# A change to a kernel

A Trainium2 kernel in Tile for eight cores. Each change is traced through the code before it is run; then its result is given, and at the end why.

## The inputs

From the reference program:

~~~python
D_MODEL = 1024
BATCH = 1
SEQ = 256
DEPTH = 2
N_A_LAYERS = DEPTH // 2
N_B_LAYERS = DEPTH - N_A_LAYERS
D_FF = 4 * D_MODEL
NORM_EPS = 1e-6
CHUNK = 128
SGU_WIDTH = D_MODEL
SGU_GROUPS = 8
SGU_GROUP_DIM = SGU_WIDTH // SGU_GROUPS
N_HEADS = 16
N_KV_HEADS = 4
HEADS_PER_GROUP = N_HEADS // N_KV_HEADS
HEAD_DIM = D_MODEL // N_HEADS
CMP_BLOCK = 32
CMP_STRIDE = 16
CMP_HIDDEN = 4 * HEAD_DIM
SEL_BLOCK = 64
N_SELECT = 16
WINDOW = 512
Q_BLOCK = 16
N_BRANCH = 3
FORCE_SCORE = 1e4
kernel_name = 'yoco_gmlp_nsa_hybrid'
_drawn_inputs = setup_float32
def setup_float32(seed: int = 0) -> dict:
    key = jax.random.key(0)
    ks = jax.random.split(key, 32)
    f32 = jnp.float32
    D = D_MODEL
    n = lambda k, shape, s: jax.random.normal(k, shape, f32) * s
    HD = N_HEADS * HEAD_DIM
    return {
        'x': n(ks[0], (BATCH, SEQ, D), 1.0),
        'c': n(ks[1], (BATCH, D), 1.0),
        'ada_w': n(ks[2], (DEPTH, D, 6 * D), D ** -0.5),
        'ada_b': n(ks[3], (DEPTH, 6 * D), 0.05),
        'norm_g': 1.0 + n(ks[4], (DEPTH, 4, D), 0.1),
        'a_w_in': n(ks[5], (N_A_LAYERS, D, 2 * SGU_WIDTH), D ** -0.5),
        'a_ln_g': 1.0 + n(ks[6], (N_A_LAYERS, SGU_WIDTH), 0.1),
        'a_ln_b': n(ks[7], (N_A_LAYERS, SGU_WIDTH), 0.05),
        'a_w_s': n(ks[8], (N_A_LAYERS, SGU_GROUPS, CHUNK, CHUNK), CHUNK ** -0.5),
        'a_b_s': 1.0 + n(ks[9], (N_A_LAYERS, SGU_GROUPS, CHUNK), 0.1),
        'a_w_out': n(ks[10], (N_A_LAYERS, SGU_WIDTH, D), SGU_WIDTH ** -0.5),
        'kv_ada_w': n(ks[11], (D, 2 * D), D ** -0.5),
        'kv_ada_b': n(ks[12], (2 * D,), 0.05),
        'kv_norm_g': 1.0 + n(ks[13], (D,), 0.1),
        'kv_w': n(ks[14], (D, 2 * N_BRANCH * N_KV_HEADS * HEAD_DIM), D ** -0.5),
        'cmp_pos': n(ks[15], (2, CMP_BLOCK, HEAD_DIM), 0.5),
        'cmp_w1': n(ks[16], (2, CMP_BLOCK * HEAD_DIM, CMP_HIDDEN), (CMP_BLOCK * HEAD_DIM) ** -0.5),
        'cmp_b1': n(ks[17], (2, CMP_HIDDEN), 0.05),
        'cmp_w2': n(ks[18], (2, CMP_HIDDEN, HEAD_DIM), CMP_HIDDEN ** -0.5),
        'cmp_b2': n(ks[19], (2, HEAD_DIM), 0.05),
        'b_w_in': n(ks[20], (N_B_LAYERS, D, HD + N_BRANCH * N_HEADS), D ** -0.5),
        'b_w_out': n(ks[21], (N_B_LAYERS, HD, D), HD ** -0.5),
        'ff_w_in': n(ks[22], (DEPTH, D, D_FF), D ** -0.5),
        'ff_w_out': n(ks[23], (DEPTH, D_FF, D), D_FF ** -0.5),
    }
def setup_float32(seed=0):
    import zlib
    import numpy as np
    out = dict(_drawn_inputs(seed))
    spreads = {}
    factors = {'a_ln_b': 3.981, 'cmp_b1': 6.759, 'cmp_b2': 3.673}
    for name, (base, spread) in spreads.items():
        noise = np.random.default_rng([zlib.crc32(name.encode()), seed]).standard_normal(out[name].shape)
        drawn = base * np.exp(spread * noise) if base else spread * noise
        out[name] = __import__('jax').numpy.asarray(drawn.astype(out[name].dtype))
    for name, factor in factors.items():
        out[name] = (out[name] * factor).astype(out[name].dtype)
    return out
def setup_inputs():
    return {k: jnp.asarray(v).astype(jnp.bfloat16) for k, v in setup_float32(0).items()}
~~~

## The kernel

This version passes the check below.

~~~python
import math
from concourse import mybir
from concourse.replica_groups import (
    PhysicalAddress,
    get_dma_mask_from_physical,
    logical_to_physical_core_id,
)
import concourse.bass as bass
AF = mybir.ActivationFunctionType
ALU = mybir.AluOpType
AX = mybir.AxisListType
BF = mybir.dt.bfloat16
F32 = mybir.dt.float32
GROUPS = [list(range(8))]
ALL = ("core_a", "core_b", "hbm")
EPS = 1e-6
NEG = -1e30
def input_shard_spec():
    return {
        "c": (None, ALL),
        "ada_w": (None, ALL, None),
        "kv_ada_w": (ALL, None),
        "a_ln_g": (None, ALL),
        "a_ln_b": (None, ALL),
        "a_w_s": (None, ALL, None, None),
        "a_b_s": (None, ALL, None),
        "a_w_out": (None, ALL, None),
        "b_w_out": (None, ALL, None),
        "ff_w_in": (None, None, ALL),
        "ff_w_out": (None, ALL, None),
        "cmp_pos": ("hbm", None, None),
        "cmp_w1": ("hbm", None, None),
        "cmp_b1": ("hbm", None),
        "cmp_w2": ("hbm", None, None),
        "cmp_b2": ("hbm", None),
    }
def kernel(tc, ins, outs):
    nc = tc.nc
    out = outs[0]
    V, S, G, T = nc.vector, nc.scalar, nc.gpsimd, nc.tensor
    vpid = nc.vector.partition_id()
    with tc.sbuf_pool(name="w", bufs=1) as wp, tc.sbuf_pool(name="a", bufs=1) as sp, \
            tc.sbuf_pool(name="big", bufs=2) as bp, \
            tc.psum_pool(name="ps", bufs=5) as pa, tc.psum_pool(name="pt", bufs=2) as pb, \
            tc.psum_pool(name="pw", bufs=1) as pw, tc.manual_schedule():
        def sb(name, shape, dt=BF):
            return sp.tile(shape, dt, name=name)
        def big(name, shape, dt=BF):
            return bp.tile(shape, dt, name=name)
        def acc(shape, dt=F32):
            return pa.tile(shape, dt, name="acc")
        def acc2(shape, dt=F32):
            return pb.tile(shape, dt, name="tp")
        def after(i, dep):
            if dep is not None:
                tc.add_manual_dep(i.ins, dep.ins.name, mybir.DependencyInfo(
                    mybir.DependencyClass.Sync, mybir.DependencyReason.DATA), reason="paced load")
        def dma(dst, src, dep=None, eng=None):
            after((eng or nc.sync).dma_start(out=dst, in_=src), dep)
        def wt(name, shape, dt=BF):
            return wp.tile(shape, dt, name=name)
        def coll(outs_, n):
            return tc.collective(replica_groups=GROUPS, shared_outs=outs_, sems=n)
        c_sb = wt("c_sb", [128, 1])
        dma(c_sb[:], ins["c"].rearrange("o p -> p o"))
        ada0 = wt("ada0", [128, 6144])
        dma(ada0[:, 0:1024], ins["ada_w"][0, :, 0:1024], eng=nc.scalar)
        S.preload_act_table_set("natural_log_exp_and_others")
        dma(ada0[:, 1024:2048], ins["ada_w"][0, :, 1024:2048])
        xa = wt("xa", [128, 2, 1024])
        dma(xa[:, 0], ins["x"][0, 0:128, :])
        dma(xa[:, 1], ins["x"][0, 128:256, :])
        vrow = wt("vrow", [23, 1024])
        dma(vrow[0:8], ins["norm_g"].rearrange("l q d -> (l q) d"), eng=nc.scalar)
        dma(vrow[8:20], ins["ada_b"].rearrange("l (q d) -> (l q) d", d=1024), eng=nc.scalar)
        pid = nc.sync.partition_id()
        grp = pid // 2
        half = pid % 2
        awin = wt("awin", [128, 8, 256])
        awv = ins["a_w_in"][0].rearrange("(p c) f -> p c f", c=8)
        dma(awin[:, 0:4, 128:256], awv[:, 0:4, bass.ds(1024 + 128 * pid, 128)])
        ones = sb("ones", [128, 256])
        V.memset(ones[:], 1.0)
        zer = sb("zer", [128, 128])
        V.memset(zer[:], 0.0)
        ident = sb("ident", [128, 128])
        G.affine_select(out=ident[:], in_=ones[:, 0:128], pattern=[[-1, 128]], compare_op=ALU.is_equal, fill=0.0,
                        base=0, channel_multiplier=1)
        cmask = sb("cmask", [128, 128])
        cmask2 = sb("cmask2", [128, 2, 256])
        V.memset(cmask2[:], 0.0)
        frow = sb("frow", [128, 512])
        krow = sb("krow", [128, 3, 2, 64])
        vrow_ = sb("vrow_", [128, 128])
        qrow = sb("qrow", [128, 134])
        kc2 = sb("kc2", [128, 2, 16])
        for z in (kc2, frow, krow, vrow_, qrow):
            V.memset(z[:], 0.0)
        xmask = sb("xmask", [128, 2, 16])
        dma(vrow[20:22], ins["kv_ada_b"].rearrange("(q d) -> q d", d=1024), eng=G)
        dma(vrow[22:23], ins["kv_norm_g"].rearrange("(o d) -> o d", o=1), eng=G)
        ws = wt("ws", [128, 128])
        lng = wt("lng", [128, 128])
        lnb = wt("lnb", [1, 128])
        bs = wt("bs", [1, 128])
        epst = sb("epst", [128, 1], F32)
        V.memset(epst[:], EPS)
        le8 = sb("le8", [128, 1], F32)
        V.memset(le8[:], math.log(8.0 * EPS))
        cT = sb("cT", [128, 16])
        V.memset(cT[:], 0.0)
        warm_ps = pw.tile([128, 512], F32, name="warm")
        def warm(n):
            for _ in range(n):
                T.matmul(warm_ps[:, 0:256], lhsT=ones[:, 0:128], rhs=ones[:], start=True, stop=True)
        ce = sb("ce", [128, 1], F32)
        S.activation(ce[:], c_sb[:], AF.Exp, scale=-1.0)
        V.tensor_scalar(out=ce[:], in0=ce[:], scalar1=1.0, scalar2=None, op0=ALU.add)
        V.reciprocal(out=ce[:], in_=ce[:])
        cact16 = sb("cact16", [128, 16])
        V.tensor_tensor(out=cact16[:], in0=ce[:].broadcast_to([128, 16]), in1=c_sb[:].broadcast_to([128, 16]), op=ALU.mult)
        cact = cact16[:, 0:1]
        def mods_mm(name, srcs):
            n = 8 * len(srcs)
            ps = acc2([128, n, 16])
            for i, w in enumerate(srcs):
                if i:
                    warm(2)
                for k in range(8):
                    T.matmul(ps[:, 8 * i + k], lhsT=w[:, k::8], rhs=cact16[:], start=True, stop=True)
            part = sb(name + "p", [128, n], F32)
            ci = V.tensor_copy(out=part[:], in_=ps[:, :, 0])
            ev = sb(name + "e", [128, 8, n], F32)
            return part, ev, ci
        def mods_sum(name, ev, n, biases):
            m = sb(name, [128, n], F32)
            V.tensor_reduce(out=m[:], in_=ev[:].rearrange("p r f -> p f r"), axis=AX.X, op=ALU.add)
            for lo, q0, nq in biases:
                V.tensor_tensor(out=m[:, lo:lo + 8 * nq].rearrange("p (q c) -> p q c", c=8),
                                in0=m[:, lo:lo + 8 * nq].rearrange("p (q c) -> p q c", c=8),
                                in1=vt[:, :, q0:q0 + nq].rearrange("p c q -> p q c"), op=ALU.add)
            return m
        def scale_of(name, sc, q):
            s = sb(name, [128, 8], F32)
            V.scalar_tensor_tensor(out=s[:], in0=sc, scalar=1.0, in1=vt[:, :, q], op0=ALU.add, op1=ALU.mult)
            return s
        def gate_of(name, gm, q):
            s = sb(name, [128, 8], F32)
            V.tensor_tensor(out=s[:], in0=gm, in1=vt[:, :, q], op=ALU.mult)
            return s
        def bcopy(name, src):
            s = sb(name, [128, 8])
            V.tensor_copy(out=s[:], in_=src)
            return s
        def ada(w, q):
            return w[:, 1024 * q:1024 * q + 1024]
        warm(12)
        m0ap, m0ae, ci = mods_mm("m0a", [ada(ada0, 0), ada(ada0, 1)])
        with coll([m0ae[:]], 1) as cc:
            inc = cc.remote_dma_broadcast_einops(m0ae[:], m0ap[:], remote_sem=cc.sems[0], repeat="R p f -> S p R f")
            cc.wait_inc(cc.sems[0], inc, acquire=[m0ae[:]])
        dma(ws[:], ins["a_w_s"][0, 0], eng=G)
        dma(lng[:], ins["a_ln_g"][:, :].broadcast_to([128, 128]), eng=G)
        dma(lnb[:], ins["a_ln_b"][:, :], eng=G)
        dma(bs[:], ins["a_b_s"][0], eng=G)
        G.affine_select(out=cmask[:], in_=zer[:], pattern=[[-1, 128]], compare_op=ALU.is_ge, fill=NEG,
                        base=0, channel_multiplier=1)
        for k in range(2):
            G.affine_select(out=xmask[:, k, :], in_=zer[:, 0:16], pattern=[[-16, 16]], compare_op=ALU.is_ge,
                            fill=NEG, base=128 * k - 31, channel_multiplier=1)
        G.memset(xmask[:, :, 15:16], -1e29)
        dma(awin[:, 4:8, 128:256], awv[:, 4:8, bass.ds(1024 + 128 * pid, 128)], dep=ci)
        dma(awin[:, :, 0:128], awv[:, :, bass.ds(128 * pid, 128)], dep=ci)
        for q in range(2, 6):
            dma(ada0[:, 1024 * q:1024 * q + 1024], ins["ada_w"][0, :, 1024 * q:1024 * q + 1024], dep=ci)
        xtok = wt("xtok", [32, 1024])
        dma(xtok[:], ins["x"][0, bass.ds(32 * pid, 32), :])
        def rstd(dst, src, scale):
            S.activation(dst, src, AF.Ln, bias=epst[0:dst.shape[0], :], scale=scale)
            S.activation(dst, dst, AF.Exp, scale=-0.5)
        ssx = sb("ssx", [128, 2, 2], F32)
        rx = sb("rx", [128, 2], F32)
        xn = sb("xn", [128, 2, 1024])
        scr = sb("scr", [128, 512])
        scr2 = sb("scr2", [128, 512])
        vt = sb("vt", [128, 8, 23])
        warm(3)
        pvt = acc2([128, 8, 24], BF)
        for c in range(8):
            T.transpose(pvt[:, c, 0:23], vrow[:, c::8], ident[0:23, 0:23])
        for k in range(2):
            S.activation(scr[:], xa[:, k, 0:512], AF.Square, accum_out=ssx[:, k, 0:1])
            V.scalar_tensor_tensor(out=scr2[:], in0=xa[:, k, 512:1024], scalar=1.0, in1=xa[:, k, 512:1024],
                                   op0=ALU.mult, op1=ALU.mult, accum_out=ssx[:, k, 1:2])
            V.tensor_tensor(out=rx[:, k:k + 1], in0=ssx[:, k, 0:1], in1=ssx[:, k, 1:2], op=ALU.add)
        V.tensor_copy(out=vt[:], in_=pvt[:, :, 0:23])
        for k in range(2):
            rstd(rx[:, k:k + 1], rx[:, k:k + 1], 1.0 / 1024)
        S.preload_act_table_set("gelu_apprx_tanh_and_others")
        V.tensor_scalar(out=xn[:, 0], in0=xa[:, 0], scalar1=rx[:, 0:1], scalar2=None, op0=ALU.mult)
        V.tensor_scalar(out=xn[:, 1], in0=xa[:, 1], scalar1=rx[:, 1:2], scalar2=None, op0=ALU.mult)
        m0a = mods_sum("m0a", m0ae, 16, [(0, 8, 2)])
        s_0 = scale_of("s_0", m0a[:, 8:16], 0)
        sh_0 = m0a[:, 0:8]
        hT = sb("hT", [128, 8, 256])
        warm(8)
        tps = [acc([128, 2, 256], BF) for _ in range(4)]
        for k in range(2):
            for c in range(8):
                T.transpose(tps[c // 2][:, c % 2, 128 * k:128 * k + 128], xn[:, k, c::8], ident[:])
        for c in range(8):
            tp = tps[c // 2][:, c % 2]
            if c in (4, 5, 7):
                S.activation(hT[:, c], tp, AF.Identity, bias=sh_0[:, c:c + 1], scale=s_0[:, c:c + 1])
            else:
                V.tensor_scalar(out=hT[:, c], in0=tp, scalar1=s_0[:, c:c + 1], scalar2=sh_0[:, c:c + 1],
                                op0=ALU.mult, op1=ALU.add)
        pv = [acc([128, 128]) for _ in range(2)]
        pu = acc([128, 256])
        for c in (0, 1, 2, 4, 3, 5, 6, 7):
            for k in range(2):
                T.matmul(pv[k][:], lhsT=hT[:, c, 128 * k:128 * k + 128], rhs=awin[:, c, 128:256],
                         start=(c == 0), stop=(c == 7))
        for c in range(8):
            T.matmul(pu[:], lhsT=awin[:, c, 0:128], rhs=hT[:, c], start=(c == 0), stop=(c == 7))
        vg = sb("vg", [128, 2, 128], F32)
        st = sb("st", [128, 2, 6], F32)
        for k in range(2):
            S.activation(vg[:, k], pv[k][:], AF.Gelu_apprx_tanh)
            sti = V.bn_stats(out=st[:, k], in_=vg[:, k])
        ste = sb("ste", [128, 8, 12], F32)
        cm = coll([ste[:]], 1)
        cc = cm.__enter__()
        inc = cc.remote_dma_broadcast_einops(ste[:], st[:].rearrange("p k s -> p (k s)"), remote_sem=cc.sems[0],
                                             repeat="R p f -> S p R f")
        uT = sb("uT", [128, 256])
        S.activation(uT[:], pu[:], AF.Gelu_apprx_tanh)
        S.preload_act_table_set("natural_log_exp_and_others")
        cc.wait_inc(cc.sems[0], inc, acquire=[ste[:]])
        cm.__exit__(None, None, None)
        awout = wt("awout", [128, 1024])
        dma(awout[:], ins["a_w_out"][0], dep=sti)
        w1a = wt("w1", [128, 8, 512])
        w2a = wt("w2", [128, 4, 1024])
        def ff_loads(w1, w2, l):
            a = ins["ff_w_in"][l].rearrange("(p c) f -> p c f", c=8)
            b = ins["ff_w_out"][l].rearrange("(c p) f -> p c f", p=128)
            return ([(w1[:, 2 * i:2 * i + 2], a[:, 2 * i:2 * i + 2]) for i in range(4)],
                    [(w2[:, i], b[:, i]) for i in range(4)])
        l1a, l2a = ff_loads(w1a, w2a, 0)
        for d, s_ in l1a:
            dma(d, s_, dep=sti)
        wsm = sb("wsm", [128, 128])
        G.affine_select(out=wsm[:], in_=ws[:], pattern=[[-1, 128]], compare_op=ALU.is_ge, fill=0.0,
                        base=0, channel_multiplier=1)
        for b in range(2):
            V.tensor_copy(out=cmask2[:, b, 128:256], in_=cmask[:])
        vsel = sb("vsel", [128, 8, 16])
        V.memset(vsel[:], 0.0)
        vsel2 = sb("vsel2", [128, 16])
        V.tensor_copy(out=vsel2[:], in_=vsel[:, bass.ds((vpid // 2) * 2, 1), :].rearrange("p o f -> p (o f)"))
        warm(8)
        tpw = acc2([128, 128], BF)
        T.transpose(tpw[:], wsm[:], ident[:])
        wT = sb("wT", [128, 128])
        V.tensor_copy(out=wT[:], in_=tpw[:])
        tpx = acc2([128, 8, 32], BF)
        for c in range(8):
            T.transpose(tpx[:, c], xtok[:, c::8], ident[0:32, 0:32])
        x0 = sb("x0", [128, 8, 32], F32)
        m0bp = sb("m0bp", [128, 24], F32)
        pmo = acc2([128, 24])
        def m0b_mm(qs_):
            for q in qs_:
                for k in range(8):
                    T.matmul(pmo[:, 8 * q + k:8 * q + k + 1], lhsT=ada(ada0, 2 + q)[:, k::8], rhs=cact,
                             start=True, stop=True)
        prs = acc([1, 128])
        T.matmul(prs[:], lhsT=ones[:, 0:1], rhs=wT[:], start=True, stop=True)
        m0b_mm([0, 1])
        rs = sb("rs", [1, 128])
        mv = sb("mv", [128, 2, 2], F32)
        for k in range(2):
            V.bn_aggr(out=mv[:, k], in_=ste[:, :, 6 * k:6 * k + 6])
        V.tensor_copy(out=rs[:], in_=prs[:])
        rv = sb("rv", [128, 2], F32)
        vc = sb("vc", [128, 2, 128])
        wr = sb("wr", [128, 2, 128])
        gm = sb("gm", [128, 256])
        rstd(rv[:], mv[:, :, 1], 1.0)
        pm = [acc([128, 128]) for _ in range(2)]
        for k in range(2):
            T.matmul(pm[k][:], lhsT=lnb[:], rhs=rs[:], start=True, stop=False)
            T.matmul(pm[k][:], lhsT=ones[0:1, 0:128], rhs=bs[:], start=False, stop=False)
        for k in range(2):
            V.scalar_tensor_tensor(out=vc[:, k], in0=vg[:, k], scalar=mv[:, k, 0:1], in1=lng[:],
                                   op0=ALU.subtract, op1=ALU.mult)
        for k in range(2):
            rvi = V.tensor_scalar(out=wr[:, k], in0=wT[:], scalar1=rv[:, k:k + 1], scalar2=None, op0=ALU.mult)
            T.matmul(pm[k][:], lhsT=vc[:, k], rhs=wr[:, k], start=False, stop=True)
        V.tensor_copy(out=x0[:], in_=tpx[:])
        for k in range(2):
            V.tensor_tensor(out=gm[:, 128 * k:128 * k + 128], in0=uT[:, 128 * k:128 * k + 128], in1=pm[k][:],
                            op=ALU.mult)
        m0b_mm([2])
        S.copy(out=m0bp[:], in_=pmo[:])
        warm(3)
        M0 = {}
        m0be = sb("m0be", [128, 8, 24], F32)
        def m0b_fin():
            m0b = mods_sum("m0b", m0be, 24, [(0, 10, 3)])
            M0["sh2"] = bcopy("sh2_0", m0b[:, 8:16])
            M0["g1"] = gate_of("g1_0", m0b[:, 0:8], 1)
            M0["s2"] = scale_of("s2_0", m0b[:, 16:24], 2)
        def rs_stage(name, lhs, rhs, nwarm, early=None, fin=None, late=None, filler=None, tail=None):
            yb = big("yb", [128, 4, 8, 2, 32])
            ye = big("ye", [128, 4, 8, 64])
            n = len(lhs)
            cm = coll([ye[:]] + [x[1][:] for x in (early, late) if x], 6)
            cc = cm.__enter__()
            def exchange(x, i):
                return cc.remote_dma_broadcast_einops(x[1][:], x[0][:], remote_sem=cc.sems[i],
                                                      repeat="R p f -> S p R f")
            if early:
                einc = exchange(early, 5)
            incs = []
            regs = {}
            info = {}
            def mm(j, ks=range(n)):
                if j not in regs:
                    regs[j] = acc([128, 8, 32])
                for k in ks:
                    T.matmul(regs[j][:], lhsT=lhs[k][:, j::8], rhs=rhs[k], start=(k == 0), stop=(k == n - 1))
            def evac(j):
                d = yb[:, j // 2, :, j % 2, :]
                if j % 2 == 0:
                    info["v"] = V.tensor_copy(out=d, in_=regs[j][:])
                else:
                    info["last"] = S.copy(out=d, in_=regs[j][:])
                    incs.append(cc.remote_dma_broadcast_einops(
                        ye[:, j // 2], yb[:, j // 2].rearrange("p s j t -> p s (j t)"), remote_sem=cc.sems[j // 2],
                        rearrange="R p S f -> S p R f"))
            if n > 1:
                for j in range(3):
                    mm(j, range(n - 1))
                for j in range(3):
                    mm(j, [n - 1])
                    evac(j)
            for j in range(3 if n > 1 else 0, 8):
                mm(j)
                evac(j)
            if tail:
                tail(info["last"])
            warm(nwarm)
            if early:
                cc.wait_inc(cc.sems[5], einc, acquire=[early[1][:]])
                fin()
            ys = []
            for q in range(4):
                cc.wait_inc(cc.sems[q], incs[q], acquire=[ye[:, q]])
                if q % 2 == 0:
                    ys.append(acc([128, 4, 32]))
                for r in range(8):
                    T.matmul(ys[-1][:, 2 * (q % 2):2 * (q % 2) + 2, :], lhsT=ident[:],
                             rhs=ye[:, q, r, :], start=(r == 0), stop=(r == 7))
                if filler:
                    filler(q)
                if late and q == 1:
                    late[2]()
                    pinc = exchange(late, 4)
            if late:
                cc.wait_inc(cc.sems[4], pinc, acquire=[late[1][:]])
            cm.__exit__(None, None, None)
            return ys, info
        def bc(t, h):
            return t[:, 4 * h:4 * h + 4].unsqueeze(2).broadcast_to([128, 4, 32])
        def resid(name, ys, gg_fn, xo, e4=None, v_mid=None, pe_mid=None, last=False):
            sq = sb(name + "sq", [128, 8, 32])
            for h in range(2):
                S.activation(sq[:, 4 * h:4 * h + 4], ys[h][:], AF.Square)
            warm(2)
            p = acc2([128, 32])
            if e4 is not None:
                T.matmul(p[:], lhsT=ones[:, 0:128], rhs=e4[:], start=True, stop=False)
            for j in range(8):
                T.matmul(p[:], lhsT=ones[:, 0:128], rhs=sq[:, j, :], start=(j == 0 and e4 is None), stop=(j == 7))
            gg = gg_fn()
            gy = sb(name + "gy", [128, 8, 32], F32)
            for h in range(2):
                V.tensor_tensor(out=gy[:, 4 * h:4 * h + 4], in0=ys[h][:], in1=bc(gg, h), op=ALU.mult)
            r1 = sb(name + "r1", [128, 32], F32)
            if e4 is None:
                S.activation(r1[:], p[:], AF.Ln, bias=epst[:], scale=1.0 / 1024)
            else:
                S.activation(r1[:], p[:], AF.Ln, scale=1.0 / 1024)
            S.activation(r1[:], r1[:], AF.Exp, scale=-0.5)
            if v_mid:
                v_mid()
            if pe_mid:
                pe_mid()
            xs = sb(name + "xs", [128, 8, 32])
            for h in range(2):
                hs = slice(4 * h, 4 * h + 4)
                V.tensor_tensor(out=gy[:, hs], in0=gy[:, hs],
                                in1=r1[:].unsqueeze(1).broadcast_to([128, 4, 32]), op=ALU.mult)
            for h in range(2):
                hs = slice(4 * h, 4 * h + 4)
                li = V.tensor_tensor(out=xs[:, hs], in0=gy[:, hs], in1=xo[:, hs], op=ALU.add)
            if last:
                return xs, li
            return gy, xs, li
        PR = {}
        def gather(name, gy, xs, xo, attn, fold, nwarm, part=None):
            xe = big("xe", [128, 8, 8, 32]) if attn else big("xe", [128, 4, 8, 2, 32])
            rinv = sb(name + "ri", [128, 32])
            rie = sb(name + "rie", [128, 8, 32])
            r2 = sb(name + "r2", [128, 32], F32) if attn else None
            r2e = sb(name + "r2e", [128, 8, 32], F32) if attn else None
            ev = sb(name + "ev", [128, 8, 16], F32) if attn else None
            cm = coll([xe[:], rie[:]] + ([r2e[:], ev[:]] if attn else []), 7 if attn else 5)
            cc = cm.__enter__()
            incs = [0] * 4
            if attn:
                pinc = cc.remote_dma_broadcast_einops(ev[:], part[:], remote_sem=cc.sems[6], repeat="R p f -> S p R f")
                for j in range(8):
                    incs[j // 2] += cc.remote_dma_broadcast_einops(xe[:, j], xs[:, j], remote_sem=cc.sems[j // 2],
                                                                   repeat="R p f -> S p R f")
            else:
                for q in range(4):
                    incs[q] = cc.remote_dma_broadcast_einops(
                        xe[:, q].rearrange("p r j t -> p r (j t)"), xs[:, 2 * q:2 * q + 2].rearrange("p j t -> p (j t)"),
                        remote_sem=cc.sems[q], repeat="R p f -> S p R f")
            sq = sb(name + "sq2", [128, 8, 32])
            S.activation(sq[:], xs[:], AF.Square)
            if attn:
                S.copy(out=krow[0:1], in_=PR["k"][:, 0:192].rearrange("o (u d) -> o u d", u=3).unsqueeze(2)
                       .broadcast_to([1, 3, 2, 64]))
                warm(3)
            p = acc2([128, 32])
            for j in range(8):
                T.matmul(p[:], lhsT=ones[:, 0:128], rhs=sq[:, j, :], start=(j == 0), stop=(j == 7))
            L = sb(name + "L", [128, 32], F32)
            S.activation(L[:], p[:], AF.Ln, bias=epst[:], scale=1.0 / 1024)
            Li = S.activation(rinv[:], L[:], AF.Exp, scale=0.5)
            e4 = None
            if attn:
                S.activation(r2[:], L[:], AF.Exp, scale=-0.5)
            inc = cc.remote_dma_broadcast_einops(rie[:], rinv[:], remote_sem=cc.sems[4], repeat="R p f -> S p R f")
            if attn:
                inc2 = cc.remote_dma_broadcast_einops(r2e[:], r2[:], remote_sem=cc.sems[5], repeat="R p f -> S p R f")
            if attn:
                cc.wait_inc(cc.sems[6], pinc, acquire=[ev[:]])
            for i in range(4):
                cc.wait_inc(cc.sems[i], incs[i], acquire=[xe[:, 2 * i:2 * i + 2] if attn else xe[:, i]])
            cc.wait_inc(cc.sems[4], inc, acquire=[rie[:]])
            if attn:
                cc.wait_inc(cc.sems[5], inc2, acquire=[r2e[:]])
            cm.__exit__(None, None, None)
            row = fold(ev) if attn else fold()
            warm(nwarm)
            if not attn:
                e4 = sb(name + "e4", [128, 32])
                S.activation(e4[:], L[:], AF.Exp, scale=2.0, bias=le8[:])
            xx = sb(name + "x", [128, 8, 32], F32)
            return xe, rie, r2e, e4, xx, row, Li
        def row_mm(w1, sh, js):
            for j in js:
                T.matmul(warm_ps[0:1, :], lhsT=sh[:, j:j + 1], rhs=w1[:, j], start=(j == 0), stop=(j == 7))
        def ff_fold(w1, w1s, s, js):
            for j in js:
                V.tensor_scalar(out=w1s[:, j], in0=w1[:, j], scalar1=s[:, j:j + 1], scalar2=None, op0=ALU.mult)
        def ff_pre(w1, M, l, adal):
            w1s = wt("w1s", [128, 8, 512])
            g2p = sb(f"g2p{l}", [128, 8], F32)
            g2e = sb(f"g2e{l}", [128, 8, 8], F32)
            st_ = {}
            def v_mid():
                ff_fold(w1, w1s, M["s2"], range(3))
            def pe_mid():
                row_mm(w1, M["sh2"], range(8))
                st_["ps"] = acc2([128, 8])
                for k in range(8):
                    T.matmul(st_["ps"][:, k:k + 1], lhsT=ada(adal, 5)[:, k::8], rhs=cact, start=True, stop=True)
            def fold():
                ff_fold(w1, w1s, M["s2"], range(3, 8))
                S.copy(out=frow[0:1, :], in_=warm_ps[0:1, :])
                S.copy(out=g2p[:], in_=st_["ps"][:])
                return w1s
            def g2_fin():
                m = mods_sum(f"g2m{l}", g2e, 8, [(0, 13 + 6 * l, 1)])
                M["g2"] = gate_of(f"g2_{l}", m[:], 3 + 4 * l)
            return v_mid, pe_mid, fold, (g2p, g2e), g2_fin
        def ff(name, xe, rie, w1s, w2, nwarm, filler=None, late=None, early=None, fin=None, tail=None):
            mids = [acc([128, 256]) for _ in range(4)]
            def mm(b, j):
                T.matmul(mids[b][:], lhsT=w1s[:, j, 128 * b:128 * b + 128],
                         rhs=xe[:, j // 2, :, j % 2, :], start=(j == 0), stop=False)
            for j in range(4):
                for b in range(4):
                    mm(b, j)
            act = sb(name + "act", [128, 4, 256])
            rl = sb(name + "rl", [128, 4, 256])
            for b in range(4):
                for j in range(4, 8):
                    mm(b, j)
                T.matmul(mids[b][:], lhsT=frow[:, 128 * b:128 * b + 128], rhs=rie[:].rearrange("p r t -> p (r t)"),
                         start=False, stop=True)
                S.activation(rl[:, b], mids[b][:], AF.Relu)
                V.tensor_tensor(out=act[:, b], in0=rl[:, b], in1=rl[:, b], op=ALU.mult)
            return rs_stage(name, [w2[:, b] for b in range(4)], [act[:, b] for b in range(4)], nwarm, filler=filler, late=late,
                            early=early, fin=fin, tail=tail)
        def residx(xx, gy, xo):
            V.tensor_tensor(out=xx[:], in0=gy[:], in1=xo[:], op=ALU.add)
        ys, info = rs_stage("a", [awout], [gm[:]], 2, early=(m0bp, m0be), fin=m0b_fin)
        ada1 = wt("ada1", [128, 6144])
        kvada = wt("kvada", [128, 2048])
        a1 = [(ada1[:, 1024 * q:1024 * q + 1024], ins["ada_w"][1, :, 1024 * q:1024 * q + 1024]) for q in range(6)]
        for d, s_ in l2a[0:3] + a1[0:1]:
            dma(d, s_, dep=info["last"])
        v_mid, pe_mid, fold, g2x, g2_fin = ff_pre(w1a, M0, 0, ada0)
        gy, xs, li = resid("A", ys, lambda: M0["g1"], x0, v_mid=v_mid, pe_mid=pe_mid)
        xe, rie, _, e4, x1, w1s, Li = gather("A", gy, xs, x0, False, fold, 0)
        dma(*l2a[3], dep=Li)
        for q in range(2):
            dma(kvada[:, 1024 * q:1024 * q + 1024], ins["kv_ada_w"][:, 1024 * q:1024 * q + 1024], dep=Li)
        residx(x1, gy, x0)
        fe = sb("fe", [32, 4, 8, 256])
        for h in range(2):
            V.memset(fe[:, h], 0.0)
        kvl = wt("kvl", [128, 8, 5, 64])
        kvv = ins["kv_w"].rearrange("(p c) f -> p c f", c=8)
        cols = [half * 256 + grp * 64, 512 + grp * 64, 1024 + grp * 64, 768 + grp * 64, 1280 + grp * 64]
        def kv_load(u, dep):
            dma(kvl[:, :, u, :], kvv[:, :, bass.ds(cols[u], 64)], dep=dep)
        bwv = ins["b_w_in"][0].rearrange("(p c) f -> p c f", c=8)
        ql = wt("ql", [128, 8, 128])
        gql = wt("gql", [128, 8, 6])
        for u in range(3):
            kv_load(u, Li)
        dma(*a1[1], dep=Li)
        dma(ql[:, 0:4], bwv[:, 0:4, bass.ds(128 * pid, 128)], dep=Li)
        m1kp = sb("m1kp", [128, 16], F32)
        m1ke = sb("m1ke", [128, 8, 16], F32)
        m1qp = sb("m1qp", [128, 16], F32)
        def m1_mm(dst, ws_):
            pm1 = acc2([128, 16])
            for q, w in enumerate(ws_):
                for k in range(8):
                    T.matmul(pm1[:, 8 * q + k:8 * q + k + 1], lhsT=w[:, k::8], rhs=cact, start=True, stop=True)
            return S.copy(out=dst[:], in_=pm1[:])
        cw1 = wt("cw1", [128, 16, 256])
        cwv = ins["cmp_w1"][0].rearrange("(c p) f -> p c f", p=128)
        def f0_tail(i):
            dma(cw1[:, 0:2], cwv[:, 0:2], dep=i)
        def m1k_mm():
            ci = m1_mm(m1kp, (ada(kvada, 0), ada(kvada, 1)))
            dma(ql[:, 4:8], bwv[:, 4:8, bass.ds(128 * pid, 128)], dep=ci)
            for q in (2, 4):
                dma(cw1[:, q:q + 2], cwv[:, q:q + 2], dep=ci)
        def f0_fill(q):
            if q == 2:
                warm(2)
        ys, info = ff("f0", xe, rie, w1s, w2a, 0, f0_fill, late=(m1kp, m1ke, m1k_mm), early=g2x, fin=g2_fin,
                      tail=f0_tail)
        cw2 = wt("cw2", [128, 2, 64])
        cpos = wt("cpos", [32, 64])
        cb1 = wt("cb1", [128, 2])
        cb2 = wt("cb2", [128, 1])
        bwout = wt("bwout", [128, 1024])
        dma(cpos[:], ins["cmp_pos"][0], dep=info["last"])
        kvw = wt("kvw", [128, 8, 384])
        qs = wt("qs", [128, 8, 128])
        gqs = wt("gqs", [128, 8, 6])
        M1 = {}
        def kvdup(u):
            for d in range(2):
                V.tensor_copy(out=kvw[:, :, 128 * u + 64 * d:128 * u + 64 * d + 64], in_=kvl[:, :, u, :])
        def m1k_fin():
            m = mods_sum("m1k", m1ke, 16, [(0, 20, 2)])
            M1["shkv"] = bcopy("sh_kv", m[:, 0:8])
            M1["skv"] = scale_of("s_kv", m[:, 8:16], 22)
        def l1_rows():
            m1_mm(m1qp, (ada(ada1, 0), ada(ada1, 1)))
            warm(3)
            PR["k"] = acc2([1, 192])
            for j in range(8):
                T.matmul(PR["k"][:], lhsT=M1["shkv"][:, j:j + 1], rhs=kvl[:, j, 0:3].rearrange("p u d -> p (u d)"),
                         start=(j == 0), stop=(j == 7))
        for u in range(3):
            kvdup(u)
        gy, xs, li = resid("B", ys, lambda: M0["g2"], x1, e4=e4, v_mid=m1k_fin, pe_mid=l1_rows)
        xb = sb("xb", [128, 16, 16])
        def l1_pre(ev):
            m = mods_sum("m1q", ev, 16, [(0, 14, 2)])
            M1["sh1"] = bcopy("sh_1", m[:, 0:8])
            M1["s1"] = scale_of("s_1", m[:, 8:16], 4)
            pp = acc2([64, 32], BF)
            T.transpose(pp[:], cpos[:], ident[0:32, 0:32])
            ppv = pp[:].rearrange("d (o two) -> d two o", two=2)
            S.copy(out=xb[0:64, :, 15], in_=ppv[:, 0, :])
            S.copy(out=xb[64:128, :, 15], in_=ppv[:, 1, :])
            for j in range(8):
                S.activation(qs[:, j], ql[:, j], AF.Copy, scale=M1["s1"][:, j:j + 1])
        xe, rie, r2e, _, x2, _, Li = gather("B", gy, xs, x1, True, l1_pre, 0, m1qp)
        for q in (6, 11):
            dma(cw1[:, q:q + 5], cwv[:, q:q + 5], dep=Li)
        dma(cb1[:], ins["cmp_b1"][0].rearrange("(c p) -> p c", p=128), dep=Li)
        dma(cw2[:], ins["cmp_w2"][0].rearrange("(c p) f -> p c f", p=128), dep=Li)
        for k in range(2):
            dma(cb2[64 * k:64 * k + 64, :], ins["cmp_b2"].rearrange("o p -> p o"), dep=Li)
        dma(gql[:], bwv[:, :, bass.ds(1024 + 6 * pid, 6)], dep=Li)
        for u in (3, 4):
            kv_load(u, Li)
        for d, s_ in a1[2:4]:
            dma(d, s_, dep=Li)
        w1b = wt("w1", [128, 8, 512])
        w2b = wt("w2", [128, 4, 1024])
        l1b, l2b = ff_loads(w1b, w2b, 1)
        riv = rie[:].rearrange("p r t -> p (r t)")
        r2v = r2e[:].rearrange("p r t -> p (r t)")
        hk = sb("hT", [128, 8, 256])
        def xj(j):
            return xe[:, j].rearrange("p r t -> p (r t)")
        for j in range(8):
            V.tensor_scalar(out=hk[:, j], in0=xj(j), scalar1=M1["skv"][:, j:j + 1], scalar2=None, op0=ALU.mult)
        def proj(w, rhs, rw, ps=None):
            ps = ps or acc([128, 256])
            for j in range(8):
                T.matmul(ps[:], lhsT=w(j), rhs=rhs(j), start=(j == 0), stop=False)
            T.matmul(ps[:], lhsT=rw, rhs=riv, start=False, stop=True)
            return ps
        def kvp(u):
            return proj(lambda j: kvw[:, j, 128 * u:128 * u + 128], lambda j: hk[:, j],
                        krow[:, u].rearrange("o d f -> o (d f)"))
        qT = sb("qT", [128, 256])
        ks = sb("ks", [128, 256])
        kw = sb("kw", [128, 256])
        rc = sb("rc", [128, 2], F32)
        rcn = sb("rcn", [128, 2], F32)
        rscr = sb("rscr", [128, 128], F32)
        pr2 = acc([1, 128])
        for j in range(8):
            T.matmul(pr2[:], lhsT=M1["sh1"][:, j:j + 1], rhs=ql[:, j], start=(j == 0), stop=(j == 7))
        S.copy(out=qrow[0:1, 0:128], in_=pr2[:])
        praw = kvp(0)
        for u in range(2):
            ps_ = slice(64 * u, 64 * u + 64)
            for z in range(2):
                def blk(a_):
                    return a_[ps_, 16 * z:16 * z + 240].rearrange("p (n e two) -> p e n two", two=2, e=8)[:, :, :, u]
                V.tensor_tensor(out=xb[ps_, 8 * z:8 * z + 8, 0:15], in0=blk(praw), in1=blk(r2v), op=ALU.mult)
        pks = kvp(1)
        V.tensor_tensor(out=ks[:], in0=pks[:], in1=r2v, op=ALU.mult)
        pq = proj(lambda j: qs[:, j], xj, qrow[:, 0:128])
        V.scalar_tensor_tensor(out=qT[:], in0=pq[:], scalar=0.125, in1=r2v, op0=ALU.mult, op1=ALU.mult)
        cw2d = wt("cw2d", [128, 2, 128])
        G.tensor_copy(out=cw2d[:, :, 0:64], in_=cw2[:])
        G.tensor_copy(out=cw2d[:, :, 64:128], in_=cw2[:])
        phid = acc2([128, 2, 16])
        for hh in range(2):
            for o in range(16):
                T.matmul(phid[:, hh], lhsT=cw1[:, o, 128 * hh:128 * hh + 128], rhs=xb[:, o],
                         start=(o == 0), stop=(o == 15))
        hb = sb("hb", [128, 2], F32)
        V.tensor_tensor(out=hb[:], in0=phid[:, :, 15], in1=cb1[:], op=ALU.add)
        hz = sb("hz", [128, 2, 15], F32)
        V.tensor_tensor(out=hz[:], in0=phid[:, :, 0:15], in1=hb[:].unsqueeze(2).broadcast_to([128, 2, 15]), op=ALU.add)
        hq = sb("hq", [128, 2, 15], F32)
        V.scalar_tensor_tensor(out=hq[:], in0=hz[:], scalar=0.044715 * 1.5957691216057308, in1=hz[:],
                               op0=ALU.mult, op1=ALU.mult)
        V.scalar_tensor_tensor(out=hq[:], in0=hq[:], scalar=1.5957691216057308, in1=hz[:],
                               op0=ALU.add, op1=ALU.mult)
        S.activation(hq[:], hq[:], AF.Exp, scale=-1.0)
        S.activation(hq[:], hq[:], AF.Ln, bias=1.0)
        S.activation(hq[:], hq[:], AF.Exp, scale=-1.0)
        for k in range(2):
            V.scalar_tensor_tensor(out=rscr[:], in0=r2v[:, 128 * k:128 * k + 128], scalar=1.0, in1=ident[:],
                                   op0=ALU.mult, op1=ALU.mult, accum_out=rc[:, k:k + 1])
        V.tensor_scalar(out=rcn[:], in0=rc[:], scalar1=-1.0, scalar2=None, op0=ALU.mult)
        SC = {}
        def prefill(k, h):
            nk = 128 * (k + 1)
            SC[k, h] = acc([128, 2, nk])
            T.matmul(SC[k, h][:], lhsT=ident[:], rhs=cmask2[:, :, 256 - nk:256], start=True, stop=False)
        den = sb("den", [128, 2, 2, 3], F32)
        nmx = sb("nmx", [128, 2, 2, 3], F32)
        sg = sb("sg", [128, 2, 2, 3], F32)
        sg2 = sb("sg2", [128, 2, 2, 3], F32)
        dg = sb("dg", [128, 2, 2, 3, 128])
        P = {}
        PT = {}
        def score(k, h):
            nk = 128 * (k + 1)
            hp = slice(64 * h, 64 * h + 64)
            for b, kt in enumerate((ks, kw)):
                T.matmul(SC[k, h][:, b], lhsT=qT[hp, 128 * k:128 * k + 128], rhs=kt[hp, 0:nk], start=False, stop=(b == 1))
        def smax(k, h):
            return V.tensor_reduce(out=nmx[:, k, h, 1:3], in_=SC[k, h][:], axis=AX.X, op=ALU.max, negate=True)
        def sexp(k, h):
            p = sb(f"p{k}{h}", [128, 2, 128 * (k + 1)])
            for b in range(2):
                S.activation(p[:, b], SC[k, h][:, b], AF.Exp, bias=nmx[:, k, h, b + 1:b + 2],
                             accum_out=den[:, k, h, b + 1:b + 2])
            P[k, h] = p
        def gain(k):
            V.reciprocal(out=sg[:, k, :, 1:3], in_=den[:, k, :, 1:3])
            V.tensor_tensor(out=sg[:, k, :, 1:3], in0=sg[:, k, :, 1:3], in1=gtv[:, k, :, 1:3], op=ALU.mult)
        def diag(k, h, E=V, bs=(1, 2)):
            for b in bs:
                E.tensor_scalar(out=dg[:, k, h, b], in0=ident[:], scalar1=sg[:, k, h, b:b + 1], scalar2=None,
                                op0=ALU.mult)
        def ptrans(k, h, eng):
            pt = acc([128, 2, k + 1, 128])
            for b in range(2):
                for kb in range(k + 1):
                    T.matmul(pt[:, b, kb], lhsT=P[k, h][:, b, 128 * kb:128 * kb + 128], rhs=dg[:, k, h, b + 1],
                             start=True, stop=True)
            PT[k, h] = sb(f"pt{k}{h}", [128, 2, k + 1, 128])
            if eng is None:
                return lambda: S.copy(out=PT[k, h][:], in_=pt[:])
            if eng == 0:
                V.tensor_copy(out=PT[k, h][:], in_=pt[:])
            else:
                S.copy(out=PT[k, h][:], in_=pt[:])
        prefill(0, 0)
        prefill(0, 1)
        pkw = kvp(2)
        V.tensor_tensor(out=kw[:], in0=pkw[:], in1=r2v, op=ALU.mult)
        hid = sb("hid", [128, 2, 15])
        G.tensor_tensor(out=hid[:], in0=hq[:], in1=hz[:], op=ALU.mult)
        V.tensor_tensor(out=gqs[:], in0=gql[:], in1=M1["s1"][:].unsqueeze(2).broadcast_to([128, 8, 6]), op=ALU.mult)
        prefill(1, 0)
        prefill(1, 1)
        pgr = acc2([1, 6])
        for j in range(8):
            T.matmul(pgr[:], lhsT=M1["sh1"][:, j:j + 1], rhs=gql[:, j], start=(j == 0), stop=(j == 7))
        S.copy(out=qrow[0:1, 128:134], in_=pgr[:])
        score(0, 0)
        smi = smax(0, 0)
        for d, s_ in [(bwout[:], ins["b_w_out"][0])] + a1[4:6]:
            dma(d, s_, dep=smi)
        sexp(0, 0)
        score(0, 1)
        smax(0, 1)
        score(1, 0)
        pc = acc2([128, 15])
        for hh in range(2):
            T.matmul(pc[:], lhsT=cw2d[:, hh], rhs=hid[:, hh], start=(hh == 0), stop=(hh == 1))
        V.tensor_scalar(out=cT[:, 0:15], in0=pc[:], scalar1=cb2[:], scalar2=None, op0=ALU.add)
        ce8 = sb("ce8", [128, 8, 16])
        cm = coll([ce8[:]], 1)
        cc = cm.__enter__()
        inc = cc.remote_dma_broadcast_einops(ce8[:], cT[:], remote_sem=cc.sems[0], repeat="R p f -> S p R f")
        cc.wait_inc(cc.sems[0], inc, acquire=[ce8[:]])
        cm.__exit__(None, None, None)
        sexp(0, 1)
        smax(1, 0)
        score(1, 1)
        smax(1, 1)
        gt = sb("gt", [128, 2, 6], F32)
        gtv = gt[:].rearrange("p k (h b) -> p k h b", h=2)
        pg = acc2([128, 2, 6])
        for k in range(2):
            for j in range(8):
                T.matmul(pg[:, k], lhsT=xj(j)[:, 128 * k:128 * k + 128], rhs=gqs[:, j],
                         start=(j == 0), stop=False)
            T.matmul(pg[:, k], lhsT=riv[:, 128 * k:128 * k + 128], rhs=qrow[:, 128:134], start=False, stop=True)
        for k in range(2):
            S.activation(gt[:, k], pg[:, k], AF.Exp, scale=rcn[:, k:k + 1])
        sexp(1, 0)
        sexp(1, 1)
        pr = acc2([1, 128])
        for j in range(8):
            T.matmul(pr[:], lhsT=M1["shkv"][:, j:j + 1], rhs=kvl[:, j, 3:5, :].rearrange("p u d -> p (u d)"),
                     start=(j == 0), stop=(j == 7))
        V.tensor_copy(out=vrow_[0:1], in_=pr[:])
        pvv = acc([128, 2, 128])
        for k in range(2):
            for j in range(8):
                T.matmul(pvv[:, k], lhsT=hk[:, j, 128 * k:128 * k + 128],
                         rhs=kvl[:, j, 3:5, :].rearrange("p u d -> p (u d)"), start=(j == 0), stop=False)
            T.matmul(pvv[:, k], lhsT=riv[:, 128 * k:128 * k + 128], rhs=vrow_[:], start=False, stop=True)
        V.tensor_scalar(out=gt[:], in0=gt[:], scalar1=1.0, scalar2=None, op0=ALU.add)
        V.reciprocal(out=gt[:], in_=gt[:])
        gain(0)
        vct = sb("vct", [64, 16])
        for h in range(2):
            hp = slice(64 * h, 64 * h + 64)
            kci = V.tensor_copy(out=kc2[hp, h], in_=ce8[hp, bass.ds((vpid // 2) * 2, 1), :].rearrange("p o f -> p (o f)"))
        V.tensor_copy(out=vct[:], in_=ce8[0:64, bass.ds((vpid // 2) * 2 + 1, 1), :].rearrange("p o f -> p (o f)"))
        for d, s_ in l1b[0:2]:
            dma(d, s_, dep=kci)
        diag(0, 0)
        diag(0, 1)
        scc = acc2([128, 2, 2, 16])
        T.matmul(scc[:], lhsT=ident[:], rhs=xmask[:].unsqueeze(2).broadcast_to([128, 2, 2, 16]), start=True, stop=False)
        for k in range(2):
            T.matmul(scc[:, k], lhsT=qT[:, 128 * k:128 * k + 128], rhs=kc2[:], start=False, stop=(k == 1))
        pcm = sb("pcm", [128, 2, 2, 16], F32)
        cs = sb("cs", [128, 2, 2, 16], F32)
        pcs = sb("pcs", [128, 2, 2, 16])
        V.tensor_reduce(out=nmx[:, :, :, 0], in_=scc[:], axis=AX.X, op=ALU.max, negate=True)
        V.tensor_tensor(out=cs[:], in0=scc[:], in1=nmx[:, :, :, 0:1].broadcast_to([128, 2, 2, 16]), op=ALU.add)
        S.activation(pcm[:], cs[:], AF.Exp)
        vv = sb("vv", [128, 2, 128])
        for k in range(2):
            S.activation(vv[:, k], pvv[:, k], AF.Copy, scale=rc[:, k:k + 1])
        pmo = acc2([128, 24])
        def m1b_mm(qs_):
            for q in qs_:
                for k in range(8):
                    T.matmul(pmo[:, 8 * q + k:8 * q + k + 1], lhsT=ada(ada1, 2 + q)[:, k::8], rhs=cact,
                             start=True, stop=True)
        warm(2)
        m1b_mm([0, 1])
        ptrans(0, 0, 1)
        ptrans(0, 1, 1)
        pvc = pa.tile([16, 64], BF, name="acc")
        T.transpose(pvc[:], vct[:], ident[0:64, 0:64])
        warm(4)
        gain(1)
        diag(1, 0, bs=(1,))
        V.tensor_reduce(out=den[:, :, :, 0], in_=pcm[:], axis=AX.X, op=ALU.add)
        diag(1, 0, bs=(2,))
        V.reciprocal(out=sg2[:, :, :, 0], in_=den[:, :, :, 0])
        diag(1, 1, bs=(1,))
        V.tensor_tensor(out=sg2[:, :, :, 0], in0=sg2[:, :, :, 0], in1=gtv[:, :, :, 0], op=ALU.mult)
        diag(1, 1, bs=(2,))
        V.tensor_tensor(out=pcs[:], in0=pcm[:], in1=sg2[:, :, :, 0:1].broadcast_to([128, 2, 2, 16]), op=ALU.mult)
        ptrans(1, 0, 1)
        ptrans(1, 1, 0)
        vcm = sb("vcm", [16, 64])
        S.copy(out=vcm[:], in_=pvc[:])
        ptcs = sb("ptcs", [16, 2, 2, 128])
        ptc = acc2([16, 2, 2, 128])
        for k in range(2):
            for h in range(2):
                T.matmul(ptc[:, k, h], lhsT=pcs[:, k, h], rhs=ident[:], start=True, stop=True)
        S.copy(out=ptcs[:], in_=ptc[:])
        oT = sb("oT", [128, 256])
        po = {}
        def pv(k, h):
            po[k, h] = acc([128, 128])
            for b in range(2):
                for kb in range(k + 1):
                    T.matmul(po[k, h][64 * h:64 * h + 64, :], lhsT=vv[:, kb, 64 * b:64 * b + 64],
                             rhs=PT[k, h][:, b, kb], start=(b == 0 and kb == 0), stop=False)
        pv(0, 0)
        pv(0, 1)
        m1b_mm([2])
        m1be = sb("m1be", [128, 8, 24], F32)
        m1bp = sb("m1bp", [128, 24], F32)
        S.copy(out=m1bp[:], in_=pmo[:])
        pv(1, 0)
        pv(1, 1)
        for k in range(2):
            for h in range(2):
                T.matmul(po[k, h][64 * h:64 * h + 64, :], lhsT=vcm[:], rhs=ptcs[:, k, h], start=False, stop=True)
            V.tensor_copy(out=oT[0:64, 128 * k:128 * k + 128], in_=po[k, 0][0:64, :])
            S.copy(out=oT[64:128, 128 * k:128 * k + 128], in_=po[k, 1][64:128, :])
        warm(3)
        M1b = {}
        def m1b_fin():
            m1b = mods_sum("m1b", m1be, 24, [(0, 16, 3)])
            M1b["g1"] = gate_of("g1_1", m1b[:, 0:8], 5)
            M1b["sh2"] = bcopy("sh2_1", m1b[:, 8:16])
            M1b["s2"] = scale_of("s2_1", m1b[:, 16:24], 6)
        ys, info = rs_stage("b", [bwout], [oT[:]], 4, early=(m1bp, m1be), fin=m1b_fin)
        for d, s_ in l1b[2:4] + l2b[0:2]:
            dma(d, s_, dep=info["last"])
        residx(x2, gy, x1)
        v_mid, pe_mid, fold, g2x, g2_fin = ff_pre(w1b, M1b, 1, ada1)
        gy, xs, li = resid("C", ys, lambda: M1b["g1"], x2, v_mid=v_mid, pe_mid=pe_mid)
        xe, rie, _, e4, x3, w1s, Li = gather("C", gy, xs, x2, False, fold, 0)
        for d, s_ in l2b[2:4]:
            dma(d, s_, dep=Li)
        residx(x3, gy, x2)
        for h in range(2, 4):
            V.memset(fe[:, h], 0.0)
        ys, info = ff("f1", xe, rie, w1s, w2b, 0, f0_fill, early=g2x, fin=g2_fin)
        xs, li = resid("D", ys, lambda: M1b["g2"], x3, e4=e4, last=True)
        pf = [acc2([32, 4, 128], BF) for _ in range(2)]
        for j in range(8):
            T.transpose(pf[j // 4][:, j % 4], xs[:, j, :], ident[:])
        fin = sb("fin", [32, 4, 32, 8])
        fv = fin[:].rearrange("t h p j -> t j h p")
        with coll([fe[:]], 4) as cc:
            for h in range(4):
                V.tensor_copy(out=fv[:, 0:4, h], in_=pf[0][:, :, 32 * h:32 * h + 32])
                S.copy(out=fv[:, 4:8, h], in_=pf[1][:, :, 32 * h:32 * h + 32])
            for arm in tc.SwitchCoreId([mybir.EngineType.Pool], n=128):
                r = arm.logical % 8
                first = arm.logical - r
                phys = [logical_to_physical_core_id(first + k) for k in range(8)]
                to = PhysicalAddress.from_phys(phys[0])
                masks = [get_dma_mask_from_physical(k, phys[0]) for k in phys]
                for h in range(4):
                    cc.remote_dma(fe[:, h, r, :], fin[:, h].rearrange("t p j -> t (p j)"), remote_sem=cc.sems[h],
                                  pid=to.pnc, routing_id=to.rid, dma_engine_mask=masks[r])
                if r == 0:
                    for h in range(4):
                        cc.wait_inc(cc.sems[h], sum(bin(m).count("1") for m in masks), acquire=[fe[:, h]])
        ov = out[0].rearrange("(r t) d -> t r d", t=32)
        for h in range(4):
            (nc.sync if h % 2 == 0 else nc.scalar).dma_start(out=ov[:, :, 256 * h:256 * h + 256], in_=fe[:, h])
~~~

## The check

Each version is built for the chip and then run in the instruction-level simulator with its race detector on. The run must end, and the outputs must be finite and agree with the reference within bounds. A version can fail by a data race, a semaphore race, a deadlock, NaN or inf, wrong values, a read of memory that it has not written, or a refusal by the build. The simulator fills memory that was never written with NaN and refuses most reads of bytes that still belong to an earlier tile. Tile gives a tile its slot at its first write; tiles of one tag take their slots in the order in which the code first writes them, while other ready work may be reordered; a deadlock over slots is found when the kernel is built.

## Change 1, to the kernel above

~~~diff
--- before.py
+++ after.py
@@ -277,12 +277,11 @@
                              start=True, stop=True)
         prs = acc([1, 128])
         T.matmul(prs[:], lhsT=ones[:, 0:1], rhs=wT[:], start=True, stop=True)
-        m0b_mm([0, 1])
+        m0b_mm([0])
         rs = sb("rs", [1, 128])
         mv = sb("mv", [128, 2, 2], F32)
         for k in range(2):
             V.bn_aggr(out=mv[:, k], in_=ste[:, :, 6 * k:6 * k + 6])
-        V.tensor_copy(out=rs[:], in_=prs[:])
         rv = sb("rv", [128, 2], F32)
         vc = sb("vc", [128, 2, 128])
         wr = sb("wr", [128, 2, 128])
@@ -295,6 +294,7 @@
         for k in range(2):
             V.scalar_tensor_tensor(out=vc[:, k], in0=vg[:, k], scalar=mv[:, k, 0:1], in1=lng[:],
                                    op0=ALU.subtract, op1=ALU.mult)
+        V.tensor_copy(out=rs[:], in_=prs[:])
         for k in range(2):
             rvi = V.tensor_scalar(out=wr[:, k], in0=wT[:], scalar1=rv[:, k:k + 1], scalar2=None, op0=ALU.mult)
             T.matmul(pm[k][:], lhsT=vc[:, k], rhs=wr[:, k], start=False, stop=True)
@@ -302,9 +302,9 @@
         for k in range(2):
             V.tensor_tensor(out=gm[:, 128 * k:128 * k + 128], in0=uT[:, 128 * k:128 * k + 128], in1=pm[k][:],
                             op=ALU.mult)
-        m0b_mm([2])
+        m0b_mm([1, 2])
         S.copy(out=m0bp[:], in_=pmo[:])
-        warm(3)
+        warm(1)
         M0 = {}
         m0be = sb("m0be", [128, 8, 24], F32)
         def m0b_fin():
@@ -799,7 +799,9 @@
         pcm = sb("pcm", [128, 2, 2, 16], F32)
         cs = sb("cs", [128, 2, 2, 16], F32)
         pcs = sb("pcs", [128, 2, 2, 16])
+        V.reciprocal(out=sg[:, 1, :, 1:3], in_=den[:, 1, :, 1:3])
         V.tensor_reduce(out=nmx[:, :, :, 0], in_=scc[:], axis=AX.X, op=ALU.max, negate=True)
+        V.tensor_tensor(out=sg[:, 1, :, 1:3], in0=sg[:, 1, :, 1:3], in1=gtv[:, 1, :, 1:3], op=ALU.mult)
         V.tensor_tensor(out=cs[:], in0=scc[:], in1=nmx[:, :, :, 0:1].broadcast_to([128, 2, 2, 16]), op=ALU.add)
         S.activation(pcm[:], cs[:], AF.Exp)
         vv = sb("vv", [128, 2, 128])
@@ -818,7 +820,6 @@
         pvc = pa.tile([16, 64], BF, name="acc")
         T.transpose(pvc[:], vct[:], ident[0:64, 0:64])
         warm(4)
-        gain(1)
         diag(1, 0, bs=(1,))
         V.tensor_reduce(out=den[:, :, :, 0], in_=pcm[:], axis=AX.X, op=ALU.add)
         diag(1, 0, bs=(2,))
~~~

### Trace

1. The diff, hunk by hunk.
 - `m0b_mm([0, 1])` becomes `m0b_mm([0])`: PE writes to `pmo` (tag `tp`, pool `pt`, 2 slots), columns 0..7 only.
 - `V.tensor_copy(out=rs[:], in_=prs[:])` moves from before the `pm` allocation to after the `vc` loop; it reads `prs` (tag `acc`, 5 slots) and writes `rs` [1,128].
 - `m0b_mm([2])` becomes `m0b_mm([1, 2])`, columns 8..23; `warm(3)` becomes `warm(1)`.
 - `gain(1)` is split into its two VectorE instructions, placed around the `nmx` reduce; the call after `warm(4)` goes.

2. Does moving `rs` put its write after a read? The matmuls `T.matmul(pm[k][:], lhsT=lnb[:], rhs=rs[:], start=True, stop=False)` stand in the loop just after `pm = [acc(...)...]`. That loop is not altered. The diff places the copy after the `vc` loop, which follows the `pm` loop. In program order, `rs` is now read by TensorE for k=0 and k=1 before any instruction has written it.

3. Could something else have written `rs`? `rs = sb("rs", [1, 128])` is a tile of pool `a`, bufs=1, with its own tag. Another name near it is `rs_stage`, a function. No memset touches it: the list `(kc2, frow, krow, vrow_, qrow)` omits it. The moved copy is its sole writer.

4. Is the hunk context consistent with that reading? The third hunk of the first group starts at old line 295 with `for k in range(2):` and `V.scalar_tensor_tensor(out=vc[:, k], ...)`. In the old code the two `pm` matmuls with `rhs=rs[:]` and `rhs=bs[:]` lie between `rstd(rv[:], mv[:, :, 1], 1.0)` and that loop. They are not in the diff as removed or re-added, so they keep their place. The read precedes the write.

5. What does the tracker do with the early read? Dependencies come from access history in the order the code is traced. The read of `rs` has no earlier write, so no RAW edge exists; the later copy gets a WAR edge on the two matmuls. Reordering the copy ahead is not possible, since the WAR edge forbids it. A tile gets its slot at its first write, so at the read `rs` has no slot at all. Either the build stops at a tile read before it is written, or the matmul consumes NaN bytes. Both are a read of memory that was never written.

6. Could the outcome be a deadlock first? The copy reads `prs` and would release its `acc` slot. Slots at this point: four `tps`, two `pv`, `pu` are earlier and evacuated by the hT and Gelu reads; then `prs`, `pm[0]`, `pm[1]` take three of five. The `pm` first writes do not need `prs` freed, so no slot cycle arises from the longer life of `prs`. This suspicion closes.

7. Does the `pmo` split break anything? Columns 0..7, then 8..15 and 16..23 are each single matmuls with `start=True, stop=True`; each overwrites its own column. The Trainium skill's PSUM page says a first-flag matmul clears bits, not data, over the bank, so finished columns survive. `S.copy(out=m0bp[:], in_=pmo[:])` follows all three. `ada0` blocks 3 and 4 are loaded earlier, by DMAs with `dep=ci`. No `tp` tile is requested between the two calls. This closes.

8. Does `warm(1)` matter? `warm_ps` is scratch there; the real row in `warm_ps[0:1, :]` is produced by `row_mm` later with start at j=0, and `warm` is not called between `row_mm` and its copy `frow[0:1, :]` in a way this hunk changes. Closed.

9. Are the operands of the early `gain(1)` ready? It reads `den[:, 1, :, 1:3]`, written by `sexp(1, 0)` and `sexp(1, 1)`, both issued before `pr`. `gtv` is finished by `V.reciprocal(out=gt[:], in_=gt[:])` ahead of `gain(0)`. `sg[:, 1]` is read first by `diag(1, 0, bs=(1,))`, later still. The neighbouring `nmx[:, :, :, 0]` reduce touches another tile. `den[..., 0]` is written afterwards, on a disjoint column. All legal VectorE fp32 operands in SBUF. Closed.

10. Weighing: the `gain` and `m0b_mm` moves hold. The `rs` move leaves two matmuls reading a tile with no earlier writer, on every schedule and every core. That is met before any NaN could reach an output, so the forecast is a read of memory that was never written.

Verdict before the run: it reads memory that it has not written, or goes out of bounds (chance of passing: 3 in 100).

### Result

The version read memory that it had not written, or went out of bounds.

~~~text
concourse.bass_interp.WorkerFailure: Worker process crashed during simulation: 1 (exit code 1)
Worker 1 raised RuntimeError: Attempt to read data for sbuf tensor rs_397 (id: 56) accessed memory that's uninitialized
~~~

## Trying a fix

Steps 2 and 5 found this fault: `rs_397` is the tile `rs`, read uninitialized in worker 1. The repair puts its reader after the moved copy. Moving the `lnb` matmuls, with `bs` opening each group, keeps the copy behind `vc` as the change intends.

~~~diff
--- before.py
+++ after.py
@@ -290,10 +290,11 @@
         pm = [acc([128, 128]) for _ in range(2)]
         for k in range(2):
-            T.matmul(pm[k][:], lhsT=lnb[:], rhs=rs[:], start=True, stop=False)
-            T.matmul(pm[k][:], lhsT=ones[0:1, 0:128], rhs=bs[:], start=False, stop=False)
+            T.matmul(pm[k][:], lhsT=ones[0:1, 0:128], rhs=bs[:], start=True, stop=False)
         for k in range(2):
             V.scalar_tensor_tensor(out=vc[:, k], in0=vg[:, k], scalar=mv[:, k, 0:1], in1=lng[:],
                                    op0=ALU.subtract, op1=ALU.mult)
         V.tensor_copy(out=rs[:], in_=prs[:])
+        for k in range(2):
+            T.matmul(pm[k][:], lhsT=lnb[:], rhs=rs[:], start=False, stop=False)
         for k in range(2):
             rvi = V.tensor_scalar(out=wr[:, k], in0=wT[:], scalar1=rv[:, k:k + 1], scalar2=None, op0=ALU.mult)
~~~

The copy now precedes both reads of `rs`. Each `pm[k]` opens with the `bs` matmul under `start=True`, adds `lnb` times `rs`, then closes with `vc` times `wr`; the sum has the same three terms, only rounded in another order. `prs`, `pm[0]` and `pm[1]` hold three of five `acc` slots, and the copy waits on no `pm`, so no cycle arises. The remaining risk is a second fault in the other moved lines, which looks small. Chance of passing: 94 in 100.

The patched version passed the check.

The run confirms that `rs` is written before both of its reads and that the sums stay within bounds; the patched version was not run on a chip. The patch cures the fault. It gives up issuing the two `lnb` matmuls ahead of the copy, while the `bs` matmuls keep their place. Putting the copy back above the `pm` loop would be another mend, at the cost of that line of the change. The other hunks were not tested alone.

## Why change 1 failed

Tile draws dependencies from the accesses already traced, so a read waits only for a write that stands before it in the code. A later write can only be ordered behind that read. The rule comes from the code's order, and the message bears it out. Before the change, the copy into `rs` stood ahead of the `pm` loop, and that order protected both matmuls.

A chip would be harmed too (not run). The code puts nothing into `rs` before the read, so the term built from `lnb` and the column sums of `wT` would enter `pm`, then `gm`, from leftover SBUF contents.

The trace in hindsight. The forecast was right. Steps 2 and 3 decided it: the read stands before the moved copy, and no other line writes `rs`. Step 4 is false in "third hunk": the hunk at old line 295 is the second of the diff, though the conclusion that the read precedes the write is right. Step 5 offered a build that stops or a matmul that consumes NaN, and neither came as written: the build accepted the version, and the simulator refused the read itself.

Step 6 holds: the hT reads evacuate the four `tps`, the Gelu reads evacuate `pv` and `pu`, and its count of three live `acc` tiles out of five is right. Step 8's closure is hedged with "in a way this hunk changes", but the code supports it: the hunk only lowers the count of an earlier `warm` call. Steps 7 and 9 agree with the patched version, which keeps both of those moves and passed.

To carry over. When a change moves a write of a tile downward, list every read of its bytes between the old and the new place, since such a read no longer waits for that write; here it was the only write, and the two `rhs=rs[:]` matmuls stayed behind and read the tile before its first write.
